# A change to a kernel

A Trainium2 kernel in raw Bass for eight cores. Each change is traced through the code before it is run; then its result is given, and at the end why.

## The inputs

From the reference program:

~~~python
D_MODEL = 1024
BATCH = 16
SEQ = 256
DEPTH = 1
DEC_BATCH = 2
DEC_SEQ = 1024
GRID_W = 64
D_CONV = D_MODEL
CONV_W = 3
DN_HEADS = 8
DN_HEAD_DIM = 128
D_DN = DN_HEADS * DN_HEAD_DIM
DN_CONV_W = 3
CHUNK = 64
D_FF = 2816
N_ADA = 9
N_IN = 3 * D_CONV + 4 * D_DN + 2 * D_MODEL + 4 * DN_HEADS
EPS = 1e-6
POS_BASE = 10000.0
def setup_inputs(seed: int = 0) -> dict:
    key = jax.random.key(seed)
    ks = jax.random.split(key, 32)
    f32 = jnp.float32
    L = DEPTH
    def nrm(k, shape, scale):
        return jax.random.normal(k, shape, f32) * scale
    dt = jnp.exp(jax.random.uniform(ks[18], (L, 2, DN_HEADS), f32, np.log(1e-3), np.log(1e-1)))
    return {
        'x_prompt': nrm(ks[0], (BATCH, SEQ, D_MODEL), 1.0),
        'x_sample': nrm(ks[1], (DEC_BATCH, DEC_SEQ, D_MODEL), 1.0),
        'state_dn_fwd': nrm(ks[2], (DEC_BATCH, L, DN_HEADS, DN_HEAD_DIM, DN_HEAD_DIM), 0.05),
        'state_dn_bwd': nrm(ks[3], (DEC_BATCH, L, DN_HEADS, DN_HEAD_DIM, DN_HEAD_DIM), 0.05),
        'c': nrm(ks[4], (DEC_BATCH, D_MODEL), 1.0),
        'c_ctx': nrm(ks[5], (D_MODEL,), 1.0),
        'ada_w': nrm(ks[6], (L, D_MODEL, N_ADA * D_MODEL), 0.5 * D_MODEL ** -0.5),
        'ada_b': nrm(ks[7], (L, N_ADA * D_MODEL), 0.02),
        'norm_ffn1': 1.0 + nrm(ks[8], (L, D_MODEL), 0.02),
        'ffn1_w_gate': nrm(ks[9], (L, D_MODEL, D_FF), D_MODEL ** -0.5),
        'ffn1_w_up': nrm(ks[10], (L, D_MODEL, D_FF), D_MODEL ** -0.5),
        'ffn1_w_down': nrm(ks[11], (L, D_FF, D_MODEL), D_FF ** -0.5),
        'norm_mix': 1.0 + nrm(ks[12], (L, D_MODEL), 0.02),
        'w_in': nrm(ks[13], (L, D_MODEL, N_IN), D_MODEL ** -0.5),
        'conv_w': nrm(ks[14], (L, CONV_W, D_CONV), CONV_W ** -0.5),
        'conv_out_w': nrm(ks[15], (L, D_CONV, D_MODEL), D_CONV ** -0.5),
        'dn_conv_w': nrm(ks[16], (L, DN_CONV_W, 3 * D_DN), DN_CONV_W ** -0.5),
        'dn_a_log': jnp.log(jax.random.uniform(ks[17], (L, 2, DN_HEADS), f32, 1.0, 16.0)),
        'dn_dt_bias': dt + jnp.log(-jnp.expm1(-dt)),
        'dn_norm_w': 1.0 + nrm(ks[19], (L, DN_HEAD_DIM), 0.02),
        'dn_out_w': nrm(ks[20], (L, D_DN, D_MODEL), D_DN ** -0.5),
        'w_o': nrm(ks[21], (L, D_MODEL, D_MODEL), D_MODEL ** -0.5),
        'norm_ffn2': 1.0 + nrm(ks[22], (L, D_MODEL), 0.02),
        'ffn2_w_gate': nrm(ks[23], (L, D_MODEL, D_FF), D_MODEL ** -0.5),
        'ffn2_w_up': nrm(ks[24], (L, D_MODEL, D_FF), D_MODEL ** -0.5),
        'ffn2_w_down': nrm(ks[25], (L, D_FF, D_MODEL), D_FF ** -0.5),
        'norm_f': 1.0 + nrm(ks[26], (D_MODEL,), 0.02),
    }
~~~

## The kernel

This version passes the check below. Parts that the changes do not touch are left out, as marked.

~~~python
import math
import numpy as np
from contextlib import ExitStack
import concourse.bass as bass
import concourse.mybir as mybir
from concourse.bass_utils import run_bass_kernel_spmd
F32 = mybir.dt.float32
BF16 = mybir.dt.bfloat16
AF = mybir.ActivationFunctionType
ALU = mybir.AluOpType
T = 1024
D = 1024
# ... lines 13 to 15 left out
H = 8
# ... lines 17 to 19 left out
MERGE = (1, 2, 4, 8, 16, 32, 64)
# ... lines 21 to 26 left out
    def up(self, key, by=1):
        self.n += by
        self.table[key] = self.n
        return self.sem, by
    def at(self, key):
        return self.sem, (self.table[key] if self.final else self.table.get(key, 1))
# ... lines 33 to 35 left out
    def wait_ge(self, sem, value):
        if self.past.get(sem.name, 0) < value:
            self.past[sem.name] = value
            self.e.wait_ge(sem, value)
def build_nc(final):
# ... lines 41 to 63 left out
    sf_out = dout("sf", [4, H, 128, 128])
    sb_out = dout("sb", [4, H, 128, 128])
    x_s = nc.dram_tensor("x_s", [D, T], F32, kind="Internal").ap()
    with ExitStack() as es:
        def sb(name, shape, dt):
            return es.enter_context(nc.sbuf_tensor("t_" + name, list(shape), dt))
        def sig(name):
            return Sig(nc, es, name, final)
# ... lines 72 to 74 left out
        ring = [sb(f"ring{i}", [128, 4096], BF16) for i in range(RING)]
        cf = sb("cf", [128, 384], F32)
        cb = sb("cb", [128, 2592], BF16)
        cl = sb("cl", [128, 48], F32)
        PT = sb("PT", [128, 256], F32)
        mod = sb("mod", [128, 72], F32)
        modx = sb("modx", [128, 64], F32)
        scb = sb("scb", [128, NT], BF16)
        sc32 = sb("sc32", [128, NT], F32)
        rstd = sb("rstd", [128, T], F32)
        scr = [sb(f"scr{i}", [128, T], F32) for i in range(2)]
        scrb = [sb(f"scrb{i}", [128, T], BF16) for i in range(2)]
        mx = sb("mx", [128, 64], F32)
# ... lines 88 to 93 stand in the diff
        epsq = sb("epsq", [128, 1], F32)
        tri = [cf[:, 0:128], cf[:, 128:256]]
        ones32 = cf[:, 256:384]
        identb = cb[:, 0:128]
        onesb = cb[:, 128:256]
        neg_y = [cb[:, 256:384], cb[:, 384:512]]
        neg_a = [cb[:, 512:640], cb[:, 640:768]]
        merge = [[cb[:, 768 + (d * 7 + i) * 128:896 + (d * 7 + i) * 128] for i in range(7)] for d in range(2)]
        pst = [es.enter_context(nc.psum_tensor(f"ps{i}", [128, 1024], F32)) for i in range(4)]
        def bank(i):
            return pst[i // 2][:, (i % 2) * 512:(i % 2) * 512 + 512]
# ... lines 105 to 116 left out
        def carve(n, dt=BF16, home="arena"):
            a = (arena if home == "arena" else xbf)[:, place[home]:place[home] + n]
            place[home] += n
            return a.bitcast(F32) if dt == F32 else a
# ... lines 121 to 127 left out
        Yh, Rm, RT, Mh, BEK = [], [], [], [], []
        for d in range(2):
            for lst in (Yh, Rm, RT, Mh, BEK):
                lst.append(tiles8(carve(1024)))
        mi = arena[:, prep:prep + 8192].rearrange("p (j t) -> p j t", j=8)
        rows32 = arena[:, prep:prep + 5120].bitcast(F32)
        fs = arena[:, prep + 5120:prep + 6656].rearrange("p (t n) -> p t n", t=8)
        fsv = fs.rearrange("p t (q s i) -> p t q s i", q=4, s=3)
        Dx = [carve(1024, F32) for _ in range(2)]
        ktok = tiles8(carve(1024))
        zs = carve(1024)
# ... lines 139 to 145 stand in the diff
        uv = carve(2048, home="x").rearrange("p (t n) -> p t n", t=16)
        wT = [tiles8(carve(1024, home="x")) for d in range(2)]
        oacc = rstd
        assert place["arena"] <= arena.shape[1] and place["x"] <= 16384, place
# ... lines 150 to 164 left out
        def over(m_, n):
            return m_.unsqueeze(1).to_broadcast([128, n, 128])
        def t8(ps):
            return ps[:, 0:1024].rearrange("p (t n) -> p t n", t=8)
        def blocks(a, b, k):
            return a.rearrange("p t (n two b) -> p t n two b", two=2, b=b)[:, :, :, k, :]
        def blocks1(a, t, b, k):
            return a[:, t, :].rearrange("p (n two b) -> p n two b", two=2, b=b)[:, :, k, :]
# ... lines 173 to 175 left out
        def flat(a):
            return a.rearrange("p t n -> p (t n)")
# ... lines 178 to 191 left out
        sqb = [flat(ktok), scrb[0][:], scrb[1][:], zs]
        def tail_pair(n):
            return pst[(2 + n) % 3]
        def t4(ps):
            return ps.rearrange("p (t n) -> p t n", t=4)
        ld_c = [sig(f"const_in{i}") for i in range(6)]
        ld_dn = [sig(f"down_in{i}") for i in range(8)]
        ld_x = [sig(f"x_in{i}") for i in range(8)]
        w_in_slot = [sig(f"weights_in_slot{i}") for i in range(RING)]
        ld_s0 = [sig(f"state_in{i}") for i in range(2)]
        st_state = [sig(f"state_out{i}") for i in range(2)]
        st_y = sig("y_out")
        silu_c, cond = sig("silu_cond"), sig("cond")
        pos_act, pos_dve = sig("pos_act"), sig("pos_dve")
        const = sig("constants_set")
        x_pos = sig("x_with_pos")
        ada_mm, mod_done, modx_done = sig("ada_mm"), sig("mod"), sig("modx")
        nsq, nmm, rln, rs = sig("norm_square"), sig("norm_mm"), sig("norm_ln"), sig("rstd")
        na, u_done, u_odd = sig("norm_scaled"), sig("u"), sig("u_odd")
        g_mm, u_mm, sg, hm = sig("gate_mm"), sig("up_mm"), sig("silu_gate"), sig("h")
        dn_mm, xup = sig("down_mm"), sig("x_updated")
        row_mm, row_act, row_dve = sig("rows_mm"), sig("rows_act"), sig("rows_dve")
        st_x = sig("x_spilled")
        pa_mm, pa_act, pa_dve = sig("qkv_mm"), sig("qkv_act"), sig("qkv_dve")
        sq_mm, vt_mm, vt_act = sig("square_sum_mm"), sig("v_turn_mm"), sig("v_turned")
        f_mm, f_act, f_dve = sig("fill_mm"), sig("fill_act"), sig("fill_dve")
# ... lines 218 to 220 left out
        kk_mm, dx_mm, dx_act, ya_dve = sig("kk_mm"), sig("exponent_mm"), sig("exponent_act"), sig("y_and_a")
        tk_dve = sig("k_scaled")
        m_mm, m_dve, r_mm, r_act, rt_mm, rt_act = sig("merge_mm"), sig("merge_dve"), sig("r_mm"), sig("r_act"), sig("rt_mm"), sig("rt_act")
        aside = sig("merge_identity")
        us_mm, u_dve, u_act, w_mm, w_act, w_dve = (
            sig("u_solved_mm"), sig("u_fwd_solved"), sig("u_bwd_solved"), sig("w_solved_mm"), sig("w_fwd_solved"), sig("w_bwd_solved"))
        sc_v, sc_o, sc_s, vn_done, o_act, o_dve, s_new, s_out = (
            sig("scan_v_mm"), sig("scan_o_mm"), sig("scan_s_mm"), sig("v_new"), sig("o_by_act"), sig("o_by_dve"), sig("state"), sig("state_f32"))
        ho_mm, ho_act, ho_dve = sig("out_norm_mm"), sig("out_norm_act"), sig("og")
        yb_mm, mi_b = sig("y_b_mm"), sig("mix_b")
        cv_act, cv_dve = sig("conv_act"), sig("conv_dve")
# ... lines 232 to 284 left out
        def _(e):
# ... lines 286 to 456 left out
            def fill(h, name):
                key = (h, name)
                q.wait_ge(*fill_freed(key))
                b = fill_bank(key)
                if name[0] == "H":
                    f, cols = stack("a", int(name[1]) // 2)[0], half_of("H" + str(int(name[1]) % 2))[0]
                    q.wait_ge(*ld_st.at(h))
                    m_ = e.matmul(b, lhsT=onesb[f, :], rhs=stackR[f, cols], start=True, stop=True)
                elif name == "T":
                    for t in range(8):
                        m_ = e.transpose(b.bitcast(BF16)[:, t * 128:(t + 1) * 128], kq[h][:, t, 0, :], identb)
                elif name == "D":
                    q.wait_ge(*loaded(("ada", 10 + h)))
                    r = slot(("ada", 10 + h))
                    for t_ in range(4):
                        for c in range(8):
                            m_ = e.matmul(b[:, t_:t_ + 1], lhsT=r[:, c * 512 + t_ * 128:c * 512 + (t_ + 1) * 128], rhs=scb[:, c:c + 1], start=(c == 0), stop=(c == 7))
                else:
                    chunk, part = {"C": (("cxab", h), 0), "X": (("cxab", h), 1), "A": (("cxab", h), 2), "B": (("cxab", h), 3),
                                   "Z": (("zg", h - 1), 0), "G": (("zg", h - 1), 1)}[name[0]]
                    q.wait_ge(*loaded(chunk))
                    r = slot(chunk)
                    cols = half_of(name)[0]
                    for c in range(8):
                        m_ = e.matmul(b, lhsT=r[:, part * 1024 + c * 128:part * 1024 + (c + 1) * 128], rhs=uT[:, c, cols], start=(c == 0), stop=(c == 7))
                m_.then_inc(*f_mm.up(key))
            def kk(h, g):
                if g == 0:
                    q.wait_ge(*(w_act.at(h - 1) if h > 0 else pa_dve.at((22, "r"))))
                else:
                    q.wait_ge(*ya_dve.at((h, 1, 0, "a")))
# ... lines 488 to 491 left out
            def exponent(h, g, a):
                for d in range(2):
                    if a == "y":
                        if g == 0:
                            q.wait_ge(*(w_dve.at(h - 1) if h > 0 else pa_dve.at((23, "r"))))
                        else:
                            q.wait_ge(*dx_act.at((h, d, 0, "a")))
                    else:
                        q.wait_ge(*dx_act.at((h, d, g, "y")))
                    e.matmul(bank(2 + d).rearrange("p (q n) -> p q n", q=4), lhsT=identb, rhs=over((neg_y if a == "y" else neg_a)[d], 4), start=True, stop=False)
                q.wait_ge(*ld_st.at(h))
                for p in range(4):
                    t = 4 * g + p
                    for d in range(2):
                        rows = stack(a, d)[2]
# ... lines 507 to 535 stand in the diff
                for d in range(2):
                    q.wait_ge(*m_dve.at((h, d, lv)))
                    q.wait_ge(*aside.at((h, d, lv)))
                    if lv == 6:
                        q.wait_ge(*rt_act.at((h, d, 5)))
                    for t in range(8):
                        i = e.matmul(bank(2 * d + lv % 2)[:, t * 64:(t + 1) * 64], lhsT=Mh[d][:, t, :], rhs=blocks1(RT[d], t, b, 1 - d), start=True, stop=True)
                    i.then_inc(*rt_mm.up((h, d, lv)))
            def solve(h):
                for d in range(2):
                    q.wait_ge(*rt_act.at((h, d, 6)))
# ... lines 547 to 551 left out
                for d in range(2):
                    q.wait_ge(*(u_act if d else u_dve).at(h))
                    q.wait_ge(*tk_dve.at((h, d, "bek")))
                    for t in range(8):
                        i = e.matmul(pst[d][:, t * 128:(t + 1) * 128], lhsT=BEK[d][:, t, :], rhs=RT[d][:, t, :], start=True, stop=True)
                    i.then_inc(*w_mm.up((h, d)))
            def state(h, d, n):
                return s0h[h % 2][:, d, :] if n == 0 else Sbf[(n - 1) % 2][:, d, :]
            def scan_v(h, n):
                if n == 0:
                    q.wait_ge(*w_act.at(h))
                    q.wait_ge(*w_dve.at(h))
                    q.wait_ge(*tk_dve.at((h, 1, "kd")))
# ... lines 565 to 571 stand in the diff
                else:
                    q.wait_ge(*s_new.at((h, 1, n - 1) if n % 2 else (h, n - 1)))
                for d in range(2):
                    i = e.matmul(bank(7)[:, d * 128:(d + 1) * 128], lhsT=wT[d][:, (n, 7 - n)[d], :], rhs=state(h, d, n), start=True, stop=True)
                i.then_inc(*sc_v.up((h, n)))
            def scan_os(h, n):
# ... lines 578 to 581 left out
                i.then_inc(*sc_s.up((h, n)))
# ... lines 583 to 592 left out
            def out_norm(h):
                q.wait_ge(*ho_act.at((h, "sq")))
# ... lines 595 to 598 left out
            for h in range(H):
# ... lines 600 to 603 left out
                for g in range(2):
# ... lines 605 to 608 left out
                    fill(h, ("X0", "X1")[g])
                    if h == 0:
                        v_turn(6 + g)
                    exponent(h, g, "a")
                    if h > 0:
                        scan_os(h - 1, g)
                    if g == 0:
                        fill(h, "C1")
# ... lines 617 to 623 stand in the diff
                    fill(h, "Z0")
                for lv in range(1, 7):
                    merge_m(h, lv)
                    if h > 0:
                        scan_v(h - 1, lv + 1)
                    name = ("Z1", "G0", "G1", "A0", "A1", "B0")[lv - 1]
                    if h > 0 or name[0] not in "ZG":
                        fill(h, name)
# ... lines 632 to 639 left out
            def dn_out(n, heads):
                j = n - 10
                ps, r, c0 = tail_pair(n), slot(("dn_out", j // 4)), (j % 4) * 128
                q.wait_ge(*loaded(("dn_out", j // 4)))
                q.wait_ge(*(ya.at(n - 5) if n < 13 else mi_b.at(n - 13)))
                for half in range(2):
                    for c in heads:
                        q.wait_ge(*ho_dve.at((c, "og")))
# ... lines 648 to 651 left out
            def tail(n):
# ... lines 653 to 658 left out
                ps = tail_pair(n)
                j = (n - 2) % 8
                c0 = (j % 4) * 128
                if n < 2:
                    q.wait_ge(*loaded(("zg", 7)))
                    r = slot(("zg", 7))
                    dense(ps, lambda c: r[:, n * 1024 + c * 128:n * 1024 + (c + 1) * 128], ucol, 8).then_inc(*tl_mm.up(n))
                else:
                    q.wait_ge(*loaded(("conv_out", j // 4)))
                    r = slot(("conv_out", j // 4))
                    dense(ps, lambda c: r[:, c * 512 + c0:c * 512 + c0 + 128], lambda c: zc[:, c, :], 8).then_inc(*ya_mm.up(j))
# ... lines 670 to 697 left out
        def _(e):
# ... lines 699 to 705 left out
            def rstd_of(k, half):
# ... lines 707 to 709 left out
                e.activation(out=rstd[:, c], in_=bank(6 + half), func=AF.Ln, scale=1.0 / D, bias=epsc[:, 0:1]).then_inc(*rln.up((k, half)))
                q.wait_ge(*rln.at((k, half)))
                e.activation(out=rstd[:, c], in_=rstd[:, c], func=AF.Exp, scale=-0.5).then_inc(*rs.up((k, half)))
# ... lines 713 to 775 left out
            def qkv_silu(i):
                q.wait_ge(*pa_dve.at((i, "conv")))
                if i < 16:
                    dst = kq[i % 8][:, :, i // 8, :]
                    e.activation(out=dst, in_=tiles8(scr[i % 2][:]), func=AF.Silu).then_inc(*pa_act.up((i, "silu")))
# ... lines 781 to 784 left out
                else:
                    q.wait_ge(*(sq_mm.at(i - 4) if i < 20 else vt_mm.at(i - 20)))
                    e.activation(out=sqb[i % 4], in_=scr[i % 2][:], func=AF.Silu).then_inc(*pa_act.up((i, "silu")))
            def v_out(h):
                q.wait_ge(*vt_mm.at(h))
                e.activation(out=flat(vtok[h]), in_=bank(7).bitcast(BF16), func=AF.Identity).then_inc(*vt_act.up(h))
            def row_out(a):
                q.wait_ge(*row_mm.at(("fr", a)))
                e.activation(out=fr[a], in_=bank(6).bitcast(BF16)[0:96, :], func=AF.Identity).then_inc(*row_act.up(f"fr{a}"))
            for i in range(25):
# ... lines 795 to 800 left out
                if i == 4:
                    q.wait_ge(*row_dve.at("dt"))
                    e.activation(out=colsT[:, 2, :].rearrange("p (t i) -> p t i", t=8), in_=RP[:, :, 0:16], func=AF.Sigmoid).then_inc(*row_act.up("beta"))
                    e.activation(out=W0, in_=W0, func=AF.Exp).then_inc(*row_act.up("e"))
                    e.activation(out=AL, in_=cl[:, 32:48], func=AF.Exp).then_inc(*row_act.up("al"))
                    q.wait_ge(*row_act.at("e"))
                    e.activation(out=W0, in_=W0, func=AF.Ln, bias=onec[:, 0:1]).then_inc(*row_act.up("sp"))
                elif i == 10:
                    q.wait_ge(*row_dve.at("tg"))
                    e.activation(out=glc[:], in_=bank(7)[:, 384:512].rearrange("p (t i) -> p t i", t=8), func=AF.Exp).then_inc(*row_act.up("glc"))
                    e.activation(out=LB, in_=BM, func=AF.Ln).then_inc(*row_act.up("lb"))
                elif i == 19:
                    q.wait_ge(*sq_mm.at(15))
                    for d in range(2):
                        e.activation(out=LK[:, :, d * 8:d * 8 + 8], in_=bank(6)[:, 0:64].rearrange("p (t i) -> p t i", t=8), func=AF.Ln, bias=epsc[:, 0:1])
                        e.activation(out=LQ[:, :, d * 8:d * 8 + 8], in_=bank(6)[:, 64:128].rearrange("p (t i) -> p t i", t=8), func=AF.Ln, scale=128.0, bias=epsq[:, 0:1]).then_inc(*row_act.up(("lq", d)))
                elif i == 21:
                    q.wait_ge(*row_dve.at("py"))
                    e.activation(out=colsT[:, 0, :].rearrange("p (t i) -> p t i", t=8), in_=Q4[:, :, 2, :], func=AF.Exp).then_inc(*row_act.up("fy"))
                    e.activation(out=colsT[:, 1, :].rearrange("p (t i) -> p t i", t=8), in_=KE, func=AF.Exp).then_inc(*row_act.up("ke"))
# ... lines 821 to 823 left out
            def fill(h, name):
                key = (h, name)
                b = fill_bank(key)
                q.wait_ge(*f_mm.at(key))
                if name == "T":
                    if h == 0:
                        q.wait_ge(*vt_mm.at(4))
                    if h > 0:
                        q.wait_ge(*tk_dve.at((h - 1, 1, "bek")))
                        q.wait_ge(*tk_dve.at((h - 1, 1, "kd")))
                    e.activation(out=flat(ktok), in_=b.bitcast(BF16), func=AF.Identity).then_inc(*f_act.up(key))
                    return
                cols, tt = half_of(name[0] + str(int(name[1]) % 2))
                if name[0] == "H":
                    d = int(name[1]) // 2
                    if h == 0:
                        q.wait_ge(*st_x.at(7))
                    elif h >= 2:
                        q.wait_ge(*sc_o.at((h - 2, 7)))
                    e.activation(out=qd[h % 2][d][:, tt, :], in_=t4(b), func=AF.Exp).then_inc(*f_act.up(key))
                elif name[0] == "Z":
                    if h > 1:
                        q.wait_ge(*ho_dve.at((h - 2, "og")))
                    e.activation(out=zs[:, cols], in_=b, func=AF.Silu).then_inc(*f_act.up(key))
                elif name[0] == "A":
                    q.wait_ge(*kk_mm.at((h, 1)))
                    q.wait_ge(*gc_dve.at((h, 1)))
                    e.activation(out=kq[h][:, tt, 1, :], in_=t4(b), func=AF.Sigmoid).then_inc(*f_act.up(key))
                else:
                    q.wait_ge(*us_mm.at((h - 1, 1)))
                    e.activation(out=vtok[h - 1][:, tt, :], in_=t4(b), func=AF.Sigmoid).then_inc(*f_act.up(key))
            def conv_mid(h):
                q.wait_ge(*f_dve.at((h, "X1")))
# ... lines 857 to 860 left out
                e.activation(out=scr[1][:], in_=scr[0][:], func=AF.Identity, scale=PT[:, 120 + h:121 + h]).then_inc(*cv_act.up((h, "mid")))
            def exponent(h, g, a):
                for d in range(2):
                    q.wait_ge(*dx_mm.at((h, d, g, a)))
                    if a == "a":
                        q.wait_ge(*ya_dve.at((h, d, g, "y")))
                    elif g == 1:
                        q.wait_ge(*ya_dve.at((h, d, 0, "a")))
# ... lines 869 to 874 stand in the diff
                    for d in range(2):
                        q.wait_ge(*r_mm.at((h, d, lv)))
                        e.activation(out=blocks(Rm[d], b, d), in_=bank(2 * d + 1 - lv % 2).rearrange("p (t n b) -> p t n b", t=8, b=b), func=AF.Identity).then_inc(*r_act.up((h, d, lv)))
                for d in range(2):
                    q.wait_ge(*rt_mm.at((h, d, lv)))
                    e.activation(out=blocks(RT[d], b, 1 - d), in_=bank(2 * d + lv % 2).rearrange("p (t n b) -> p t n b", t=8, b=b), func=AF.Identity).then_inc(*rt_act.up((h, d, lv)))
            def u_out(h):
# ... lines 882 to 884 left out
                e.activation(out=uv[:, 8:16, :], in_=t8(pst[1]), func=AF.Identity).then_inc(*u_act.up(h))
            def w_out(h):
                q.wait_ge(*w_mm.at((h, 0)))
                if h > 0:
                    q.wait_ge(*sc_v.at((h - 1, 7)))
                e.activation(out=flat(wT[0]), in_=pst[0][:], func=AF.Identity).then_inc(*w_act.up(h))
            def scan(h, n):
# ... lines 892 to 898 stand in the diff
                e.activation(out=scrb[1][:], in_=oacc[:], func=AF.Square).then_inc(*ho_act.up((h, "sq")))
            def out_rs(h):
                ps = pst[3]
# ... lines 902 to 908 stand in the diff
                    v_out(5)
                for g in range(2):
                    exponent(h, g, "y")
                    if h == 0:
                        v_out(6 + g)
                    exponent(h, g, "a")
                    if h > 0:
# ... lines 916 to 921 stand in the diff
                        fill(h, "H3")
                    if lv == 2:
                        conv_mid(h)
                    name = ("Z0", "Z1", "G0", "G1", "A0", "A1")[lv - 1]
                    if h > 0 or name[0] == "A":
                        fill(h, name)
# ... lines 928 to 936 left out
            for n in range(8):
                scan(7, n)
                if n == 0:
                    q.wait_ge(*tl_mm.at(0))
                    q.wait_ge(*ho_dve.at((6, "og")))
                    e.activation(out=zs, in_=tail_pair(0)[:], func=AF.Silu).then_inc(*tl_act.up(0))
                elif n == 1:
                    q.wait_ge(*tl_mm.at(1))
                    e.activation(out=flat(vtok[7]), in_=tail_pair(1)[:], func=AF.Sigmoid).then_inc(*tl_act.up(1))
# ... lines 946 to 952 left out
        def _(e):
            q = Lane(e)
            def derive_scale(k, normcol):
                e.scalar_tensor_tensor(out=modx[:, k * 8:k * 8 + 8], in0=mod[:, (3 * k + 1) * 8:(3 * k + 2) * 8], scalar=1.0,
                                       in1=PT[:, normcol:normcol + 8], op0=ALU.add, op1=ALU.mult).then_inc(*modx_done.up((k, 0)))
# ... lines 958 to 961 left out
            def ada(g0, g1):
                q.wait_ge(*ada_mm.at(g1 - 1))
                e.tensor_tensor(out=mod[:, g0 * 4:g1 * 4], in0=bank(7)[:, g0 * 4:g1 * 4], in1=PT[:, g0 * 4:g1 * 4], op=ALU.add).then_inc(*mod_done.up(g0))
                q.wait_ge(*mod_done.at(g0))
            def x_update(k, j, half):
                c, m = slice(half * 512, half * 512 + 512), half * 8 + j
                if k == 1:
                    q.wait_ge(*ld_x[j].at(1))
                    q.wait_ge(*wo_mm.at((j, half)))
                    ps = wo_bank(m)
                else:
                    q.wait_ge(*dn_mm.at((k // 2, j, half)))
                    ps = down_bank(k // 2, m)
                e.scalar_tensor_tensor(out=xT[:, j, c], in0=ps, scalar=modx[:, 24 + k * 8 + j:25 + k * 8 + j], in1=xT[:, j, c],
                                       op0=ALU.mult, op1=ALU.add).then_inc(*xup.up((k, j, half)))
            def normed(k, j, half):
                c = slice(half * 512, half * 512 + 512)
                q.wait_ge(*rs.at((k, half)))
# ... lines 980 to 1004 left out
            def up(l, f0, f1):
                if f0 == 0:
                    for half in range(2):
                        c = slice(half * 512, half * 512 + 512)
                        for ft in range(3):
                            key = (l, ft) if half else (l, ft, 0)
                            q.wait_ge(*sg.at(key))
                            q.wait_ge(*u_mm.at(key))
                            e.tensor_tensor(out=hT[:, ft, c], in0=scrb[ft % 2][:, c], in1=first_bank(2 * ft + 1), op=ALU.mult).then_inc(*hm.up(key))
                for ft in range(max(3, f0), f1):
                    q.wait_ge(*sg.at((l, ft)))
                    q.wait_ge(*u_mm.at((l, ft)))
                    e.tensor_tensor(out=hT[:, ft, :], in0=scrb[ft % 2][:], in1=gu_pair(2 * ft + 1)[:], op=ALU.mult).then_inc(*hm.up((l, ft)))
# ... lines 1018 to 1042 left out
            e.tensor_scalar(out=PS_, in0=PS_, scalar1=cl[:, 3:4], scalar2=None, op0=ALU.mult).then_inc(*pos_dve.up("ps"))
            e.tensor_scalar(out=PC_, in0=PC_, scalar1=cl[:, 3:4], scalar2=None, op0=ALU.mult).then_inc(*pos_dve.up("pc"))
            q.wait_ge(*pos_dve.at("pc"))
            for j in range(NT):
# ... lines 1047 to 1054 left out
                e.tensor_tensor(out=xv, in0=xv, in1=src, op=ALU.add).then_inc(*x_pos.up(j))
            q.wait_ge(*ld_c[2].at(0))
            for half in range(2):
                c = slice(half * 512, half * 512 + 512)
                q.wait_ge(*rs.at((0, half)))
# ... lines 1060 to 1064 left out
            for half in range(2):
                c = slice(half * 512, half * 512 + 512)
                for j in range(1, NT, 2):
                    q.wait_ge(*na.at((0, j, half)))
                    e.tensor_scalar(out=uT[:, j, c], in0=xn[:, j, c], scalar1=modx[:, j:j + 1], scalar2=mod[:, j:j + 1], op0=ALU.mult, op1=ALU.add).then_inc(*u_odd.up((0, j, half)))
# ... lines 1070 to 1075 left out
            e.tensor_copy(out=Fb, in_=cl[:, 4:5].to_broadcast([128, 15])).then_inc(*const.up(3))
# ... lines 1077 to 1081 left out
            def taps_left(src, dst, w0, w2, s_, key):
                e.scalar_tensor_tensor(out=dst[:, 1:T], in0=src[:, 0:T - 1], scalar=w0, in1=dst[:, 1:T], op0=ALU.mult, op1=ALU.add).then_inc(*s_.up((*key, "l")))
# ... lines 1084 to 1087 left out
            def taps_right(src, dst, w0, w2, s_, key):
                q.wait_ge(*s_.at((*key, "t")))
                e.scalar_tensor_tensor(out=dst[:, 0:T - 1], in0=src[:, 1:T], scalar=w2, in1=dst[:, 0:T - 1], op0=ALU.mult, op1=ALU.add).then_inc(*s_.up((*key, "r")))
                q.wait_ge(*s_.at((*key, "r")))
                e.tensor_tensor(out=dst[:, 64:1024:64], in0=dst[:, 64:1024:64], in1=tf0, op=ALU.subtract)
                e.tensor_tensor(out=dst[:, 63:1023:64], in0=dst[:, 63:1023:64], in1=tf1, op=ALU.subtract).then_inc(*s_.up((*key, "conv")))
# ... lines 1094 to 1100 left out
            def fill(h, name):
                key = (h, name)
                b = fill_bank(key)
                q.wait_ge(*f_mm.at(key))
                if name == "D":
                    g4 = (10 + h) * 4
                    e.tensor_tensor(out=mod[:, g4:g4 + 4], in0=b[:, 0:4], in1=PT[:, g4:g4 + 4], op=ALU.add).then_inc(*f_dve.up(key))
                    return
                cols = half_of(name)[0]
                if name[0] == "C":
                    q.wait_ge(*(cv_dve.at((h - 1, "conv")) if h > 0 else pa_act.at((22, "silu"))))
                    e.tensor_copy(out=scr[0][:, cols], in_=b).then_inc(*f_dve.up(key))
                    return
                if name[0] == "X":
                    q.wait_ge(*f_dve.at((h, "C" + name[1])))
                    e.tensor_tensor(out=scr[0][:, cols], in0=scr[0][:, cols], in1=b, op=ALU.mult).then_inc(*f_dve.up(key))
                    return
                q.wait_ge(*cv_dve.at((h, "conv")))
                if h == 6:
                    q.wait_ge(*ld_st.at(7))
                e.tensor_tensor(out=zc[:, h, cols], in0=scr[1][:, cols], in1=b, op=ALU.mult).then_inc(*f_dve.up(key))
            def conv_taps(h, part):
                q.wait_ge(*cv_act.at((h, "mid")))
                part(scr[0], scr[1], PT[:, 112 + h:113 + h], PT[:, 128 + h:129 + h], cv_dve, (h,))
            def k_scaled(h, d):
                q.wait_ge(*f_act.at((h, "T")))
                if h > 0:
# ... lines 1128 to 1133 stand in the diff
                    q.wait_ge(*f_act.at((h, ("H1", "H3")[d])))
                    e.tensor_tensor(out=qd[h % 2][d], in0=qd[h % 2][d], in1=kq[h][:, :, 1, :], op=ALU.mult).then_inc(*gc_dve.up((h, d)))
            def y_and_a(h, g, a):
                q.wait_ge(*kk_mm.at((h, g)))
                ps = pst[0][:].rearrange("p (t m n) -> p t m n", t=4, m=2)
                for d in range(2):
                    q.wait_ge(*dx_act.at((h, d, g, a)))
                    dx = Dx[d].rearrange("p (t n) -> p t n", t=4)
                    if a == "y":
                        e.scalar_tensor_tensor(out=Yh[d][:, 4 * g:4 * g + 4, :], in0=ps[:, :, 0, :], scalar=-1.0, in1=dx, op0=ALU.mult, op1=ALU.mult).then_inc(*ya_dve.up((h, d, g, "y")))
                    else:
                        e.tensor_tensor(out=Am[h % 2][d][:, 4 * g:4 * g + 4, :], in0=ps[:, :, 1, :], in1=dx, op=ALU.mult).then_inc(*ya_dve.up((h, d, g, "a")))
            def y_hat(h, g):
                for d in range(2):
# ... lines 1148 to 1167 stand in the diff
            def w_out(h):
                q.wait_ge(*w_mm.at((h, 1)))
                e.tensor_copy(out=flat(wT[1]), in_=pst[1][:]).then_inc(*w_dve.up(h))
            def scan_v(h, n):
                q.wait_ge(*sc_v.at((h, n)))
                e.tensor_tensor(out=vnew, in0=uv[:, n:16 - n:15 - 2 * n, :], in1=bank(7)[:, 0:256].rearrange("p (d n) -> p d n", d=2), op=ALU.subtract).then_inc(*vn_done.up((h, n)))
            def scan_os(h, n):
                q.wait_ge(*sc_s.at((h, n)))
                for d in range(2):
                    t = (n, 7 - n)[d]
                    cur = s0h[h % 2][:, d, :] if n == 0 else Sbf[(n - 1) % 2][:, d, :]
                    nxt = Sbf[n % 2][:, d, :]
                    gl = glc[:, t, d * 8 + h:d * 8 + h + 1]
                    ps = bank(7)[:, 256 + d * 128:384 + d * 128]
                    if n % 2 == 0:
# ... lines 1183 to 1194 stand in the diff
                        q.wait_ge(*o_act.at((h, 3)))
                    acc = pair_of(oacc, n)
# ... lines 1197 to 1203 stand in the diff
            for i in range(24):
                qkv_taps(i)
                if i == 1:
                    q.wait_ge(*row_mm.at("rp"))
                    e.tensor_copy(out=RP, in_=bank(6)[:, 0:256].rearrange("p (t i) -> p t i", t=8)).then_inc(*row_dve.up("rp"))
                    q.wait_ge(*row_dve.at("rp"))
                    e.tensor_tensor(out=W0, in0=RP[:, :, 16:32], in1=cl[:, 16:32].unsqueeze(1).to_broadcast([128, 8, 16]), op=ALU.add).then_inc(*row_dve.up("dt"))
                elif i == 5:
# ... lines 1212 to 1220 left out
                elif i == 20:
# ... lines 1222 to 1224 left out
                    e.scalar_tensor_tensor(out=Q4[:, :, 2, :], in0=LK, scalar=-0.5, in1=GC, op0=ALU.mult, op1=ALU.add).then_inc(*row_dve.up("fy"))
                    e.scalar_tensor_tensor(out=LK, in0=LK, scalar=-0.5, in1=LB, op0=ALU.mult, op1=ALU.add).then_inc(*row_dve.up("lkb"))
# ... lines 1227 to 1229 left out
                    e.tensor_tensor(out=Q4[:, :, 3, :], in0=LK, in1=GC, op=ALU.subtract).then_inc(*row_dve.up("py"))
# ... lines 1231 to 1243 left out
            for h in range(H):
                for g in range(2):
                    if g:
                        fill(h, "C1")
                    y_and_a(h, g, "y")
                    if h > 0:
# ... lines 1250 to 1266 stand in the diff
                    elif lv == 4:
                        conv_taps(h, taps_right)
                    elif lv == 5:
                        fill(h, "D")
                        k_scaled(h, 0)
                    elif lv == 6:
                        k_scaled(h, 1)
                    if h > 0:
                        scan_os(h - 1, lv + 1)
                fill(h, "B0")
# ... lines 1277 to 1284 stand in the diff
            derive_gate(1, 1.0)
            derive_scale(2, 88)
            derive_gate(2, 0.5)
            def mix_a(j):
                q.wait_ge(*ya_mm.at(j))
                e.tensor_tensor(out=tiles8(mi[:, j, :]), in0=kq[j][:, :, 1, :], in1=t8(tail_pair(2 + j)), op=ALU.mult).then_inc(*ya.up(j))
# ... lines 1291 to 1297 left out
            for j in range(NT):
# ... lines 1299 to 1301 left out
                e.tensor_tensor(out=scr[j % 2][:], in0=flat(vtok[j]), in1=tail_pair(10 + j)[:], op=ALU.mult).then_inc(*mi_b.up(j))
                q.wait_ge(*mi_b.at(j))
                e.tensor_tensor(out=mi[:, j, :], in0=mi[:, j, :], in1=scr[j % 2][:], op=ALU.add).then_inc(*mi_a.up(j))
# ... lines 1305 to 1308 left out
        def _(e):
# ... lines 1310 to 1323 left out
            def state(h):
                if h >= 2:
                    q.wait_ge(*sc_o.at((h - 2, 0)))
                    q.wait_ge(*s_new.at((h - 2, 1, 0)))
# ... lines 1328 to 1346 left out
            for d in range(2):
                e.tensor_copy(out=Mh[d], in_=over(identb, 8)).then_inc(*aside.up((0, d, 1)))
            state(0)
            state(1)
            for h in range(H):
# ... lines 1352 to 1354 left out
                for lv in range(1, 6):
                    for d in range(2):
                        q.wait_ge(*rt_mm.at((h, d, lv)))
                        e.tensor_copy(out=stale(Mh[d], MERGE[lv], d), in_=stale(over(identb, 8), MERGE[lv], d)).then_inc(*aside.up((h, d, lv + 1)))
                if h + 1 < H:
                    for d in range(2):
                        q.wait_ge(*rt_mm.at((h, d, 6)))
                        e.tensor_copy(out=blocks(Mh[d], 64, d), in_=blocks(over(identb, 8), 64, d)).then_inc(*aside.up((h + 1, d, 1)))
# ... lines 1363 to 1370 left out
        def _(e):
            q = Lane(e)
            e.dma_start(out=cl[:], in_=cl_in[:, :]).then_inc(*ld_c[1].up(0, 16))
# ... lines 1374 to 1396 left out
            for h in range(H):
                for n4 in range(4):
                    if n4 == 1 and h + 2 < H:
                        q.wait_ge(*f_mm.at((h + 1, "H3")))
                        stacks(h + 2, "y")
                        stacks(h + 2, "a")
                    for d in range(2):
# ... lines 1404 to 1410 stand in the diff
                e.dma_start(out=xT[:, j, :], in_=x_s[j * 128:(j + 1) * 128, :]).then_inc(*ld_x[j].up(1, 16))
            for d in range(2):
                q.wait_ge(*st_state[d].at(31))
            for half in range(2):
                for j in range(NT):
                    q.wait_ge(*yt_done.at((j, half)))
                    e.dma_start(out=y_out[j * 128:(j + 1) * 128, half * 512:(half + 1) * 512], in_=xT[:, j, half * 512:(half + 1) * 512]).then_inc(*st_y.up((j, half), 16))
            q.wait_ge(*st_y.at((7, 1)))
    return nc
def _consts():
# ... lines 1421 to 1445 left out
def kernel(x_prompt, x_sample, state_dn_fwd, state_dn_bwd, c, c_ctx, ada_w, ada_b,
# ... lines 1447 to 1473 left out
    for core in range(8):
# ... lines 1475 to 1495 left out
        cl = np.zeros((128, 48), f32)
# ... lines 1497 to 1518 left out
~~~

## The check

Each version is built for the chip and then run in the instruction-level simulator with its race detector on. The run must end, and the outputs must be finite and agree with the reference within bounds. A version can fail by a data race, a semaphore race, a deadlock, NaN or inf, wrong values, a read of memory that it has not written, or a refusal by the build. The simulator fills memory that was never written with NaN and refuses most reads of bytes that still belong to an earlier tile.

## Change 1, to the kernel above

~~~diff
--- before.py
+++ after.py
@@ -88,6 +88,7 @@
         colsT = sb("colsT", [128, 4, 128], F32)
         stackL = sb("stackL", [128, T], BF16)
         stackR = sb("stackR", [128, T], BF16)
+        So32b = sb("So32b", [128, 2, 128], F32)
         glc = sb("glc", [128, 8, 16], F32)
         onec = sb("onec", [128, 1], F32)
         epsc = sb("epsc", [128, 1], F32)
@@ -139,7 +140,7 @@
         vnew = carve(256).rearrange("p (d n) -> p d n", d=2)
         Sbf = [carve(256).rearrange("p (d n) -> p d n", d=2) for _ in range(2)]
         s0h = [carve(256).rearrange("p (d n) -> p d n", d=2) for _ in range(2)]
-        So32 = carve(512, F32).rearrange("p (d n) -> p d n", d=2)
+        So32 = [carve(512, F32).rearrange("p (d n) -> p d n", d=2), So32b[:]]
         Am = [[tiles8(carve(1024, home="x")) for d in range(2)] for b in range(2)]
         qd = [[tiles8(carve(1024, home="x")) for d in range(2)] for b in range(2)]
         kd = [[tiles8(carve(1024, home="x")) for d in range(2)] for b in range(2)]
@@ -507,29 +508,27 @@
                         i = e.matmul(bank(2 + d)[:, p * 128:(p + 1) * 128], lhsT=stackL[rows, t * 128:(t + 1) * 128], rhs=stackR[rows, t * 128:(t + 1) * 128], start=False, stop=(p == 3))
                         if p == 3:
                             i.then_inc(*dx_mm.up((h, d, g, a)))
+            def first_r(h):
+                for d in range(2):
+                    q.wait_ge(*ya_dve.at((h, d, "rt")))
+                    q.wait_ge(*dx_act.at((h, d, 1, "a")))
+                    for t in range(8):
+                        i = e.transpose(bank(2 + d).bitcast(BF16)[:, t * 128:(t + 1) * 128], RT[d][:, t, :], identb)
+                    i.then_inc(*m_mm.up((h, d, 0)))
             def merge_m(h, lv):
                 for d in range(2):
-                    if lv == 0:
-                        q.wait_ge(*ya_dve.at((h, d, 1, "yh")))
+                    q.wait_ge(*r_act.at((h, d, lv - 1)))
+                    if lv == 1:
                         q.wait_ge(*ya_dve.at((h, 1, 1, "a")))
-                        q.wait_ge(*dx_act.at((h, 1, 1, "a")))
-                    elif lv == 1:
-                        q.wait_ge(*m_dve.at((h, d, 0)))
-                    else:
-                        q.wait_ge(*r_act.at((h, d, lv - 1)))
                     for t in range(8):
-                        if lv == 0:
-                            i = e.matmul(pst[d][:, t * 128:(t + 1) * 128], lhsT=Yh[d][:, t, :], rhs=identb, start=True, stop=True)
-                        else:
-                            i = e.matmul(bank(2 * d + lv % 2)[:, t * 64:(t + 1) * 64], lhsT=Yh[d][:, t, :], rhs=blocks1(Rm[d], t, MERGE[lv], d), start=True, stop=True)
+                        i = e.matmul(bank(2 * d + lv % 2)[:, t * 64:(t + 1) * 64], lhsT=Yh[d][:, t, :], rhs=blocks1(Rm[d], t, MERGE[lv], d), start=True, stop=True)
                     i.then_inc(*m_mm.up((h, d, lv)))
             def merge_r(h, lv):
                 b = MERGE[lv]
                 if lv < 6:
                     for d in range(2):
                         q.wait_ge(*m_dve.at((h, d, lv)))
-                        if lv > 1:
-                            q.wait_ge(*rt_act.at((h, d, lv - 1)))
+                        q.wait_ge(*(rt_act.at((h, d, lv - 1)) if lv > 1 else ya_dve.at((h, d, "rt"))))
                         for t in range(8):
                             i = e.matmul(bank(2 * d + 1 - lv % 2)[:, t * 64:(t + 1) * 64], lhsT=RT[d][:, t, :], rhs=blocks1(Mh[d], t, b, d), start=True, stop=True)
                         i.then_inc(*r_mm.up((h, d, lv)))
@@ -565,7 +564,7 @@
                     q.wait_ge(*ld_s0[h % 2].at(h))
                     if h > 0:
                         q.wait_ge(*s_new.at((h - 1, 7)))
-                        q.wait_ge(*ho_dve.at((h - 1, "n")))
+                        q.wait_ge(*ho_act.at((h - 1, "rs")))
                     else:
                         q.wait_ge(*vt_act.at(7))
                         q.wait_ge(*row_act.at("fr0"))
@@ -617,7 +616,7 @@
                     else:
                         fill(h, "H0")
                         fill(h, "H1")
-                merge_m(h, 0)
+                first_r(h)
                 fill(h, "H2")
                 fill(h, "H3")
                 if h > 0:
@@ -869,6 +868,10 @@
                     elif h > 0:
                         q.wait_ge(*ya_dve.at((h - 1, d, 1, "a")))
                     e.activation(out=Dx[d], in_=bank(2 + d), func=AF.Exp).then_inc(*dx_act.up((h, d, g, a)))
+            def first_r(h):
+                for d in range(2):
+                    q.wait_ge(*m_mm.at((h, d, 0)))
+                    e.activation(out=flat(Rm[d]), in_=bank(2 + d).bitcast(BF16), func=AF.Identity).then_inc(*r_act.up((h, d, 0)))
             def merge_r(h, lv):
                 b = MERGE[lv]
                 if lv < 6:
@@ -892,7 +895,7 @@
                 if n < 4:
                     q.wait_ge(*sc_o.at((h, n)))
                     if h > 0:
-                        q.wait_ge(*ho_dve.at((h - 1, "n")))
+                        q.wait_ge(*ho_dve.at((h - 1, "og")))
                     e.activation(out=pair_of(oacc, n), in_=bank(6)[:, 0:256].rearrange("p (t n) -> p t n", t=2), func=AF.Identity).then_inc(*o_act.up((h, n)))
             def out_sq(h):
                 q.wait_ge(*o_dve.at((h, 7)))
@@ -902,7 +905,8 @@
                 q.wait_ge(*ho_mm.at(h))
                 e.activation(out=ps[:], in_=ps[:], func=AF.Ln, scale=1.0 / 128, bias=epsc[:, 0:1]).then_inc(*ho_act.up((h, "ln")))
                 q.wait_ge(*ho_act.at((h, "ln")))
-                e.activation(out=ps[:], in_=ps[:], func=AF.Exp, scale=-0.5).then_inc(*ho_act.up((h, "rs")))
+                q.wait_ge(*cv_dve.at((min(h + 1, 7), "conv")))
+                e.activation(out=scr[0][:], in_=ps[:], func=AF.Exp, scale=-0.5).then_inc(*ho_act.up((h, "rs")))
             for h in range(H):
                 fill(h, "T")
                 if h == 0:
@@ -916,6 +920,7 @@
                         scan(h - 1, g)
                 fill(h, "H0")
                 fill(h, "H1")
+                first_r(h)
                 for lv in range(1, 7):
                     if lv == 1:
                         fill(h, "H2")
@@ -1128,6 +1133,9 @@
                     q.wait_ge(*w_mm.at((h - 1, d)))
                 e.tensor_tensor(out=BEK[d], in0=ktok, in1=colv(0, d * 8 + h), op=ALU.mult).then_inc(*tk_dve.up((h, d, "bek")))
             def k_decayed(h, d):
+                q.wait_ge(*f_act.at((h, "T")))
+                if h >= 2:
+                    q.wait_ge(*sc_s.at((h - 2, 7)))
                 e.tensor_tensor(out=kd[h % 2][d], in0=ktok, in1=colv(1, d * 8 + h), op=ALU.mult).then_inc(*tk_dve.up((h, d, "kd")))
             def decays(h):
                 for d in range(2):
@@ -1148,20 +1156,18 @@
                     t = slice(4 * g, 4 * g + 4)
                     q.wait_ge(*ya_dve.at((h, d, g, "y")))
                     e.tensor_tensor(out=Yh[d][:, t, :], in0=Yh[d][:, t, :], in1=over(identb, 4), op=ALU.add).then_inc(*ya_dve.up((h, d, g, "yh")))
-                for d in range(2):
-                    q.wait_ge(*ya_dve.at((h, d, g, "yh")))
-                    e.tensor_tensor(out=RT[d][:, t, :], in0=Yh[d][:, t, :], in1=over(merge[1 - d][0], 4), op=ALU.mult).then_inc(*ya_dve.up((h, d, g, "rt")))
+            def first_rt(h):
+                for d in range(2):
+                    q.wait_ge(*ya_dve.at((h, d, 1, "yh")))
+                    e.tensor_tensor(out=RT[d], in0=Yh[d], in1=over(merge[1 - d][0], 8), op=ALU.mult).then_inc(*ya_dve.up((h, d, "rt")))
             def merge_m(h, lv):
+                b = MERGE[lv]
                 for d in range(2):
                     q.wait_ge(*m_mm.at((h, d, lv)))
-                    if lv == 0:
-                        e.tensor_tensor(out=Rm[d], in0=t8(pst[d]), in1=over(merge[d][0], 8), op=ALU.mult).then_inc(*m_dve.up((h, d, 0)))
-                    else:
-                        b = MERGE[lv]
-                        if lv == 1:
-                            q.wait_ge(*aside.at((h, d, 1)))
-                        e.tensor_tensor(out=blocks(Mh[d], b, d), in0=bank(2 * d + lv % 2).rearrange("p (t n b) -> p t n b", t=8, b=b),
-                                        in1=blocks(over(merge[d][lv], 8), b, d), op=ALU.mult).then_inc(*m_dve.up((h, d, lv)))
+                    if lv == 1:
+                        q.wait_ge(*aside.at((h, d, 1)))
+                    e.tensor_tensor(out=blocks(Mh[d], b, d), in0=bank(2 * d + lv % 2).rearrange("p (t n b) -> p t n b", t=8, b=b),
+                                    in1=blocks(over(merge[d][lv], 8), b, d), op=ALU.mult).then_inc(*m_dve.up((h, d, lv)))
             def u_out(h):
                 q.wait_ge(*us_mm.at((h, 0)))
                 e.tensor_copy(out=uv[:, 0:8, :], in_=t8(pst[0])).then_inc(*u_dve.up(h))
@@ -1183,12 +1189,12 @@
                         e.scalar_tensor_tensor(out=nxt, in0=cur, scalar=gl, in1=ps, op0=ALU.mult, op1=ALU.add).then_inc(*s_new.up((h, d, n)))
                     else:
                         k = h * 4 + n // 2
-                        if k > 0:
-                            q.wait_ge(*st_state[d].at(k - 1))
-                        e.scalar_tensor_tensor(out=So32[:, d, :], in0=cur, scalar=gl, in1=ps, op0=ALU.mult, op1=ALU.add).then_inc(*s_out.up((d, k)))
+                        if k > 1:
+                            q.wait_ge(*st_state[d].at(k - 2))
+                        e.scalar_tensor_tensor(out=So32[k % 2][:, d, :], in0=cur, scalar=gl, in1=ps, op0=ALU.mult, op1=ALU.add).then_inc(*s_out.up((d, k)))
                 if n % 2 == 1:
                     q.wait_ge(*s_out.at((1, h * 4 + n // 2)))
-                    e.tensor_scalar(out=Sbf[n % 2], in0=So32, scalar1=cl[:, 5:6], scalar2=None, op0=ALU.mult).then_inc(*s_new.up((h, n)))
+                    e.tensor_scalar(out=Sbf[n % 2], in0=So32[(h * 4 + n // 2) % 2], scalar1=cl[:, 5:6], scalar2=None, op0=ALU.mult).then_inc(*s_new.up((h, n)))
                 if n >= 4:
                     q.wait_ge(*sc_o.at((h, n)))
                     if n == 4:
@@ -1197,7 +1203,7 @@
                     e.tensor_tensor(out=acc, in0=acc, in1=bank(6)[:, 0:256].rearrange("p (t n) -> p t n", t=2), op=ALU.add).then_inc(*o_dve.up((h, n)))
             def out_norm(h):
                 q.wait_ge(*ho_act.at((h, "rs")))
-                e.scalar_tensor_tensor(out=oacc[:], in0=oacc[:], scalar=cl[:, 0:1], in1=pst[3][:], op0=ALU.mult, op1=ALU.mult).then_inc(*ho_dve.up((h, "n")))
+                e.scalar_tensor_tensor(out=oacc[:], in0=oacc[:], scalar=cl[:, 0:1], in1=scr[0][:], op0=ALU.mult, op1=ALU.mult).then_inc(*ho_dve.up((h, "n")))
                 q.wait_ge(*ho_dve.at((h, "n")))
                 q.wait_ge(*(f_act.at((h + 1, "Z1")) if h < 7 else tl_act.at(0)))
                 e.tensor_tensor(out=kq[h][:, :, 0, :], in0=tiles8(oacc[:]), in1=tiles8(zs), op=ALU.mult).then_inc(*ho_dve.up((h, "og")))
@@ -1250,17 +1256,24 @@
                         scan_v(h - 1, g)
                     if not g:
                         fill(h, "C0")
-                    fill(h, ("X0", "X1")[g])
-                    y_and_a(h, g, "a")
-                    y_hat(h, g)
+                        fill(h, "X0")
+                        y_and_a(h, g, "a")
+                        y_hat(h, g)
+                    else:
+                        y_hat(h, g)
+                        first_rt(h)
+                        fill(h, "X1")
+                        y_and_a(h, g, "a")
                     if h > 0:
                         scan_os(h - 1, g)
-                merge_m(h, 0)
+                k_decayed(h, 0)
                 for lv in range(1, 7):
                     merge_m(h, lv)
                     if h > 0:
                         scan_v(h - 1, lv + 1)
-                    if lv == 2:
+                    if lv == 1:
+                        k_decayed(h, 1)
+                    elif lv == 2:
                         decays(h)
                     elif lv == 3:
                         conv_taps(h, taps_left)
@@ -1277,8 +1290,6 @@
                 u_out(h)
                 fill(h, "B1")
                 w_out(h)
-                for d in range(2):
-                    k_decayed(h, d)
                 if h > 0:
                     out_norm(h - 1)
             q.wait_ge(*f_dve.at((7, "D")))
@@ -1404,7 +1415,7 @@
                         k = h * 4 + n4
                         q.wait_ge(*s_out.at((d, k)))
                         seg = n4 if d == 0 else 3 - n4
-                        e.dma_start(out=(sf_out, sb_out)[d][seg, h], in_=So32[:, d, :]).then_inc(*st_state[d].up(k, 16))
+                        e.dma_start(out=(sf_out, sb_out)[d][seg, h], in_=So32[k % 2][:, d, :]).then_inc(*st_state[d].up(k, 16))
             q.wait_ge(*sc_o.at((7, 7)))
             q.wait_ge(*st_x.at(7))
             for j in range(NT):
~~~

### Trace

**Step 1. Hunks in order.**
- `So32b`: a new SBUF tensor, [128,2,128] F32, 1 KiB per partition.
- `So32` becomes a list: the old carve and `So32b[:]`.
- PE: `first_r` transposes `RT[d]` into banks 2 and 3. `merge_m` loses level 0. `merge_r` level 1 waits on "rt".
- PE `scan_v(h,0)`: `ho_dve "n"` becomes `ho_act "rs"`. The PE loop calls `first_r`.
- ACT: `first_r` copies banks 2 and 3 into `Rm`. `scan` waits for "og". `out_rs` writes `scr[0]` after `cv_dve (min(h+1,7),"conv")`. The ACT loop calls `first_r`.
- DVE: `k_decayed` gains two waits and moves earlier. `first_rt` replaces the per-g RT write. `merge_m` level 0 goes.
- DVE `scan_os`: `So32[k % 2]`, with the wait changed from `at(k - 1)` to `at(k - 2)`.
- DVE `out_norm` reads `scr[0]`. The loop puts `y_hat` and `first_rt` ahead of X1 for g=1.
- SP: the store reads `So32[k % 2]`.

**Step 2. Is `first_r` ordered on its banks?** Bank 2+d last held the exponent for g=1 "a", read by ACT's Exp. PE waits `dx_act.at((h, d, 1, "a"))` and then `ya_dve (h,d,"rt")`, so both input and bank are ready. Eight 128-column bf16 transposes fill 2 KiB, one bank. Runs are even and aligned, the case in which the Trainium skill's PSUM page says each element lands at its own address.

`merge_m` level 1 writes bank 1 for d=0 and bank 3 for d=1. Bank 1 held `kk` g=1, closed by `q.wait_ge(*ya_dve.at((h, 1, 1, "a")))`. Bank 3 is closed by `r_act (h,1,0)`. In `merge_r` level 1 the `Rm` matmuls write banks 0 and 2; PE has passed the `ya_dve (h,1,1,"a")` wait (bank 0) and both `r_act (h,d,0)` waits (bank 2) by then, and the `RT` matmuls write banks 1 and 3 behind `m_dve (h,d,1)`. No conflict here.

**Step 3. Values and old readers of `Rm` and `RT`.** Before, `Rm` was Yh transposed times `merge[d][0]`, and `RT` was Yh times `merge[1-d][0]`. Transposing `RT` gives the same if the two masks are transposes of each other. `_consts` is left out, but the forward/backward naming fits. ACT's `Rm` write follows `m_mm (h,d,0)`, a PE instruction later than all reads of `Rm` in head h-1, and matmuls finish in order. DVE's `RT` write follows `kk_mm(h,1)`, later on PE than `w_mm(h-1)`. Closed as far as printed.

**Step 4. Can the new order deadlock?** DVE at g=1 runs C1, y, `scan_v`, `y_hat`, `first_rt`, X1, a, `scan_os`. `y_hat` and `first_rt` wait only for DVE's own "y" and "yh". PE issues X1, exponent "a" and `scan_os` before `first_r`; ACT runs Exp "a", H0 and H1 before its own `first_r`. No edge runs backwards. The DVE "a" increment comes after "rt", so the level-1 wait has a later value, as needed.

**Step 5. Does `scr[0]` collide with the convolution?** `out_rs(h-1)` waits `cv_dve (h,"conv")`; the taps that read `scr[0]` complete before that increment. The next writer is DVE `fill(h+1,"C0")`, after `out_norm(h-1)` on DVE, which itself waits for "n". The call of `out_rs` is in left-out lines, but it needs DVE's `scan_os(h-1,7)` of level 6, so it falls after `conv_mid` of level 2. For h=7 the minimum gives key 7, which exists. PSUM pair 3 is last read by ACT's Exp, so `scan_v` waiting for "rs" frees it. The "og" wait in `scan` also covers the second read of `oacc`.

**Step 6. Is the earlier `k_decayed` safe?** `ktok` is ready by `f_act (h,"T")`. `kd[h % 2]` was last read by `scan_s` of head h-2, closed by `q.wait_ge(*sc_s.at((h - 2, 7)))`. `fill T` waits for both "bek" and "kd" of h-1, so the reversed order of those increments loses nothing. `scan_v(h,0)` waits for "kd", and the w matmul for "bek" separately.

At h=0, `kd` lies in the x home, which is being spilled under `st_x`. DVE has already written `Am`, in the same home, but where it waits for the spill is in left-out lines. This stays open without a printed fault. `colsT` row 1 is written by ACT before "T", and ACT's queue is strict FIFO.

**Step 7. `So32` double buffer, first trips.** The writer:
`if k > 1: q.wait_ge(*st_state[d].at(k - 2))`
The store:
`e.dma_start(..., in_=So32[k % 2][:, d, :]).then_inc(*st_state[d].up(k, 16))`
- k=0: no wait, buffer 0, `s_out (d,0)`; SP issues store 0, `st_state[d]` 0 to 16.
- k=1: no wait, buffer 1; SP issues store 1, 16 to 32. SP's printed loop waits only for `s_out`, so nothing requires store 0 to be complete.
- k=2: DVE waits for `st_state[d]` >= 16 and overwrites buffer 0.

Which increments meet 16? Stores 0 and 1 may both be in flight, on one semaphore. The skill's DMA page says a DMA's 16 is a sum of +1 increments from engines that finish independently (HWDGE writes any unused share at once), that completion is not FIFO per issuing engine, and that two in-flight DMAs sharing a semaphore can fill each other's count. So 16 can be, for example, 12 from store 0 and 4 from store 1, with store 0 still reading buffer 0.

**Step 8. Does anything else order store k-2 before store k-1?** Middle trip, k=17 (h=4, n=3): DVE waits for 16·16 = 256. Store 16 was issued after `s_out (d,16)`, which needed only `st_state.at(14)` = 240. Stores 15 and 16 may therefore both be out at the wait, and 256 can mix them. Last trip, k=31: the wait is for 480, with stores 29 and 30 possibly out. `Sbf`'s tensor_scalar and `s_new` wait only for `s_out`. The wait `st_state[d].at(31)` comes only at the end and needs the full total.

The old `at(k - 1)` allowed at most one store in flight per semaphore. The change removes that without giving each buffer its own semaphore. This does not close.

**Step 9. The rest.** `Sbf` reads `So32[(h*4 + n//2) % 2]`, the same k as the write. `So32b` is written at k=1 before any read. All new ACT, DVE and PE operands are in memories these engines reach. Two SBUF inputs in `out_norm` both start at partition 0.

**Step 10. Weighing.** The merge rewrite, `scr[0]` and `kd` hold up in the printed lines. The fault is the wait on `st_state[d]` at k=2: increments of two unordered DMAs can meet it. The buffer overwrite it should guard is a data race as its consequence, but the ambiguous wait comes first. The expectation is a semaphore race report; the remaining doubt is whether the detector treats stores of one queue as ordered.

Verdict before the run: it fails with a semaphore race (chance of passing: 14 in 100).

### Result

The version failed with a semaphore race.

~~~text
SemaphoreRace: DVE (I-11810) waits for semaphore $128 s_state_out0 >= 16, which can be met by SP (I-13609) (incremented it to 16) and also by SP (I-13622) (incremented it to 32): on hardware the wait may pass after either.
~~~

## Trying a fix

Steps 7 and 8 already found this. DVE's I-11810 is the wait on st_state[0] for >= 16 at k=2; SP's I-13609 and I-13622 are stores 0 and 1, both possibly in flight. Each So32 buffer needs its own completion semaphore per direction.

~~~diff
--- before.py
+++ after.py
@@ -201,5 +201,5 @@
         w_in_slot = [sig(f"weights_in_slot{i}") for i in range(RING)]
         ld_s0 = [sig(f"state_in{i}") for i in range(2)]
-        st_state = [sig(f"state_out{i}") for i in range(2)]
+        st_state = [sig(f"state_out{i}") for i in range(4)]
         st_y = sig("y_out")
         silu_c, cond = sig("silu_cond"), sig("cond")
@@ -1191,5 +1191,5 @@
                         k = h * 4 + n // 2
                         if k > 1:
-                            q.wait_ge(*st_state[d].at(k - 2))
+                            q.wait_ge(*st_state[d + 2 * ((k + 1) % 2)].at(k - 2))
                         e.scalar_tensor_tensor(out=So32[k % 2][:, d, :], in0=cur, scalar=gl, in1=ps, op0=ALU.mult, op1=ALU.add).then_inc(*s_out.up((d, k)))
                 if n % 2 == 1:
@@ -1416,5 +1416,5 @@
                         q.wait_ge(*s_out.at((d, k)))
                         seg = n4 if d == 0 else 3 - n4
-                        e.dma_start(out=(sf_out, sb_out)[d][seg, h], in_=So32[k % 2][:, d, :]).then_inc(*st_state[d].up(k, 16))
+                        e.dma_start(out=(sf_out, sb_out)[d][seg, h], in_=So32[k % 2][:, d, :]).then_inc(*st_state[d + 2 * ((k + 1) % 2)].up(k, 16))
             q.wait_ge(*sc_o.at((7, 7)))
             q.wait_ge(*st_x.at(7))
@@ -1423,4 +1423,5 @@
             for d in range(2):
                 q.wait_ge(*st_state[d].at(31))
+                q.wait_ge(*st_state[d + 2].at(30))
             for half in range(2):
                 for j in range(NT):
~~~

Store k now shares a semaphore only with stores of its own buffer and direction. It follows s_out (d,k), which follows the wait for store k-2, so one store at most is in flight per semaphore. The last waits cover k=30 and k=31. Two semaphores are added to a count partly in left-out lines; a left-out use of st_state, or the spill ordering of kd left open in Step 6, could still fail. Passing is likelier than not. Chance of passing: 77 in 100.

The patched version passed the check.

The run confirms that the race report is gone and no second fault shows, in the simulator only; the patched version was not run on a chip. The patch cures the fault and keeps both `So32` buffers: each of the four signals has at most one store in flight, and the final waits for k=31 and k=30 cover them all. It gives up no overlap of the change, only two more semaphores.

## Why change 1 failed

The deciding rule comes from the message and the Trainium skill's DMA page: partial increments of two DMAs sharing a semaphore can together reach a count before the first has landed. Before the change, the single buffer's wait `at(k - 1)` left one store outstanding per direction, so each count could come from completed stores only.

On a chip the early pass could let DVE overwrite a buffer still being read, so harm is possible; not run.

The trace in hindsight. Step 7 decided it: at k=2 the wait for 16 can mix stores 0 and 1. Step 8's 256 and 480 recount correctly.

False words, none changing the outcome:
- Step 2: "waits `dx_act.at((h, d, 1, "a"))` and then `ya_dve (h,d,"rt")`"; the code waits for "rt" first.
- Step 7: "waits only for `s_out`"; SP also waits `f_mm.at((h + 1, "H3"))` at `n4 == 1` while `h + 2 < H`. That does not make the store before it complete.
- Step 8: "needed only `st_state.at(14)` = 240"; that DVE write also follows `sc_s.at((h, n))`.
- Step 8: "`s_new` wait only for `s_out`"; at even n the instruction that increments `s_new` has no `s_out` wait and follows `sc_s.at((h, n))`. Neither it nor the odd case has a wait on `st_state` of its own.

Steps 3, 5 and 6 leaned on left-out lines (`_consts`, the `out_rs` call, the spill wait). The patched version keeps those edits, so the simulator settles them there, not for a chip.

To carry over. When a buffer stored by DMA is doubled and its reuse wait moves from the last store to the one before, check that each buffer's stores have their own completion semaphore, or that the later store is ordered after the reuse wait or after the completion of the stores it counts, since a shared count cannot tell two in-flight DMAs apart.
